# A change to a kernel

A Trainium2 kernel in raw Bass. Each change is traced through the code before it is run; then its result is given, and at the end why.

## The inputs

From the reference program:

~~~python
D_MODEL = 1024
BATCH = 1
SEQ = 256
DEPTH = 1
LRU_WIDTH = 1024
LRU_HEADS = 16
LRU_HEAD_DIM = LRU_WIDTH // LRU_HEADS
LRU_CONV = 4
LRU_C = 8.0
HYENA_WIDTH = 1024
HYENA_ORDER = 2
HYENA_CONV = 3
FILTER_EMB = 33
FILTER_BANDS = (FILTER_EMB - 1) // 2
FILTER_HIDDEN = 64
DECAY_FAST = 0.3
DECAY_SLOW = 1.5
DECAY_TARGET = 1e-2
N_BRANCHES = 2
IN_COLS = 2 * LRU_WIDTH + (HYENA_ORDER + 1) * HYENA_WIDTH + N_BRANCHES * D_MODEL
N_EXPERTS = 16
CAPACITY_FACTOR = 2
D_FF_EXPERT = 2 * D_MODEL
EPS = 1e-6
DEPTH_2 = 2
CHUNK = 64
N_MEM = 256
HEAD_DIM = 64
A_HEADS = 6
A_WIDTH = A_HEADS * HEAD_DIM
A_DECAY_LORA = 32
A_ICLR_LORA = 32
A_VRES_LORA = 32
A_GATE_LORA = 64
A_GN_EPS = 64e-5
A_PROJ = 3 * A_WIDTH + A_DECAY_LORA + A_ICLR_LORA + A_GATE_LORA
B_HEADS = 6
B_WIDTH = B_HEADS * HEAD_DIM
B_PREV_CHUNKS = 8
B_BAND = (B_PREV_CHUNKS + 1) * CHUNK
REL_MAX = 256
N_REL = CHUNK - 1 + REL_MAX + 1
C_GROUPS = 4
C_GROUP_DIM = 64
C_WIDTH = C_GROUPS * C_GROUP_DIM
X_HEADS = 4
def setup_inputs(seed=0):
    out = dict(first_inputs(seed))
    for name, value in second_inputs(seed + 1).items():
        if name != "x":
            out[name + "_2"] = value
    return out
def setup_inputs(seed=0):
    import zlib
    import numpy as np
    out = dict(_drawn_inputs(seed))
    spreads = {}
    factors = {'g_mix': 3.905,
     'lru_b_r': 8.0,
     'lru_b_i': 8.0,
     'conv_b_b': 8.0,
     'filt_b1': 5.806,
     'filt_b2': 2.816,
     'filt_freq': 8.0,
     'g_ffn': 3.399,
     'g_final': 4.459,
     'a_k_k_2': 8.0,
     'a_gn_b_2': 6.207,
     'b_q_gain_2': 5.756,
     'b_k_gain_2': 5.164,
     'norm_cross_2': 4.269,
     'norm_mem_2': 2.908,
     'x_q_gain_2': 4.378,
     'x_k_gain_2': 4.433}
    for name, (base, spread) in spreads.items():
        noise = np.random.default_rng([zlib.crc32(name.encode()), seed]).standard_normal(out[name].shape)
        drawn = base * np.exp(spread * noise) if base else spread * noise
        out[name] = __import__('jax').numpy.asarray(drawn.astype(out[name].dtype))
    for name, factor in factors.items():
        out[name] = (out[name] * factor).astype(out[name].dtype)
    return out
~~~

## The kernel

This version passes the check below. Parts that the changes do not touch are left out, as marked.

~~~python
import math
from contextlib import ExitStack
import numpy as np
import concourse.bass as bass
from concourse import mybir
F32 = mybir.dt.float32
F32R = mybir.dt.float32r
ALU = mybir.AluOpType
ACT = mybir.ActivationFunctionType
AXX = mybir.AxisListType.X
P = 128
T = 256
TT = T // P
D = 1024
KD = D // P
SLOT = 2048
RING = 4
ERING = 16
ESLOTS = 24
# ... lines 20 to 33 left out
def param_columns():
    cols, at = {}, 0
    sizes = [("g_mix", 8), ("conv_a_w", 32), ("conv_a_b", 8), ("lru_b_r", 16), ("lru_b_i", 16),
             ("lru_lambda", 16), ("conv_b_w", 72), ("conv_b_b", 24), ("filt_b1", 1), ("filt_b2", 1),
# ... lines 38 to 50 left out
    cols, at = {}, 0
# ... lines 52 to 57 left out
def constants():
# ... lines 59 to 91 left out
                          inv.reshape(4, P, T).transpose(1, 0, 2).reshape(P, 4 * T)], axis=1)
    f4 = np.float32
    tt = np.linspace(0.0, 1.0, T, dtype=f4)[:, None]
    w = f4(2.0 * math.pi / T) * np.arange(T, dtype=f4)[:, None]
    f = np.linspace(1e-4, 15, 16, dtype=f4)[None, :]
    z = np.concatenate([tt, np.cos(w * f), -np.sin(w * f)], axis=-1)
# ... lines 98 to 108 stand in the diff
    after = []
    def ffn(l, which):
        for f in range(FSTEPS + 1):
            if f < FSTEPS:
                after.append(((which, l, "gate", f), f, f"{which}_wi", (l, f)))
                after.append(((which, l, "up", f), f, f"{which}_wi", (l, FSTEPS + f)))
            if f:
                after.append(((which, l, "down", f - 1), f - 1, f"{which}_wo", (l, f - 1)))
# ... lines 117 to 123 left out
    return plan, moe, after
class Banks:
    def __init__(self, plan, banks, sems):
        self.banks, self.sems, self.reader, self.count, self.at = banks, sems, [], [], {}
        seen = {"act": 0, "dve": 0, None: 0}
        for g, (key, reader) in enumerate(plan):
            seen[reader] += 1
            self.at[key] = g
            self.reader.append(reader)
            self.count.append(seen[reader])
        self.next = 0
    def bank(self, key):
        return self.banks[self.at[key] % 4]
    def was_read(self, eng, key):
        g = self.at[key]
        eng.wait_ge(self.sems[self.reader[g]], self.count[g])
    def claim(self, pe, key):
        g = self.at[key]
        assert g == self.next, (key, g, self.next)
        self.next += 1
        if g >= 4 and self.reader[g - 4]:
            pe.wait_ge(self.sems[self.reader[g - 4]], self.count[g - 4])
# ... lines 146 to 154 stand in the diff
        for f in range(FSTEPS):
            plan.append(((which, l, "gate", f), "dve"))
            plan.append(((which, l, "up", f), "dve"))
    for l in range(LAYERS):
        ffn(l, "ffn1")
        for part, count, reader in (("mix_in", 11, "dve"), ("mix_out", 4, "dve"), ("x_q", 4, "dve"),
                                    ("x_o", 4, "dve")):
            plan += [(((part, l), i), reader) for i in range(count)]
        ffn(l, "ffn2")
    return plan
def small_plan():
    plan = []
# ... lines 167 to 179 stand in the diff
        for tt in range(TT):
            for half in range(2):
                for d in range(2):
                    add("dve", "taps", n, tt, half, d)
        for m in range(4):
            for half in range(2):
# ... lines 186 to 201 left out
    for l in range(LAYERS):
# ... lines 203 to 220 left out
        for kind in range(3):
            for i in range(2):
                add("act", "lora", l, kind, i)
# ... lines 224 to 260 left out
def program(nc, A, out):
    ctx = ExitStack()
    with ctx:
# ... lines 264 to 270 left out
        def S(name):
            if name not in sems:
                sems[name] = ctx.enter_context(nc.semaphore(name))
            return sems[name]
# ... lines 275 to 280 left out
        sq = sb("sq", [P, KD, T])
# ... lines 282 to 292 left out
        psd = [ctx.enter_context(nc.psum_tensor(f"psd{i}", [P, 512], F32)) for i in range(4)]
        psx = [ctx.enter_context(nc.psum_tensor(f"psx{i}", [P, 512], F32)) for i in range(4)]
        def at(kib, *shape, parts=P):
            n = math.prod(shape)
            v = scr[0:parts, int(kib * 256):int(kib * 256) + n]
            assert kib * 256 + n <= SCR
            names = " ".join("abcd"[:len(shape)])
            return v if len(shape) == 1 else v.rearrange(
                f"p ({names}) -> p {names}", **{k: s for k, s in zip("abcd", shape)})
        def pc(name, i=0, lo=0, hi=P):
            return par[lo:hi, PCOL[name] + i:PCOL[name] + i + 1]
# ... lines 304 to 308 left out
        plan, MOE, after = stream_plan()
        AFTER = MOE + EXPERTS * ESLOTS
        SN = {(k, i): n for n, (k, i, _, _) in enumerate(plan)}
        SN.update({(k, i): AFTER + n for n, (k, i, _, _) in enumerate(after)})
        dense_slots = [n for n in range(AFTER + len(after)) if not MOE <= n < AFTER]
        dense_at = {n: j for j, n in enumerate(dense_slots)}
# ... lines 315 to 324 left out
        d_read = {"act": S("dense_read_act"), "dve": S("dense_read_dve")}
        x_read = {"act": S("small_read_act"), "dve": S("small_read_dve")}
        DB = Banks(dense_plan(), psd, d_read)
        XB = Banks(small_plan(), psx, x_read)
        def slot_of(key):
            return SN[key if key in SN else (key, key[3])]
        def d_ready(eng, key):
            eng.wait_ge(slots_done, slot_of(key) + 1)
            return DB.bank(key)
        def x_ready(eng, *key):
            eng.wait_ge(x_done, XB.at[key] + 1)
            return XB.bank(key)
# ... lines 337 to 349 left out
        def cut_ahead(cutter, key):
            n = slot_of(key)
            last = max(s for s in dense_slots if (s < MOE) == (n < MOE))
            cutter.upto(min(dense_slots[min(dense_at[n] + 2, len(dense_slots) - 1)], last))
        def prime(cutter, key):
            cutter.upto(dense_slots[dense_at[slot_of(key)] + 1])
        def m2(bank):
            return bank[:, :].rearrange("p (m t) -> p m t", m=2)
# ... lines 358 to 363 left out
        def x_made(eng, part, l, i):
            if part == "g_final":
                eng.wait_ge(h_ready, 4 * NORMS.index(part) + i + 1)
            elif part in ("moe_acc", "ffn1", "ffn2"):
                XB.was_read(eng, (part, i) if l is None else (part, l, i))
            else:
                DB.was_read(eng, (part if l is None else (part, l), i))
        def hx_at(kib, *shape):
            n = math.prod(shape)
            names = " ".join("abcd"[:len(shape)])
            return hx[:, int(kib * 256):int(kib * 256) + n].rearrange(
# ... lines 375 to 381 stand in the diff
        filt_w, zT = rstd, at(72, T, parts=33)
        gated = at(88, 8, T)
        h_tok, onehot = at(0, TT, D), at(8, TT, EXPERTS, CAP)
        weighted, PT, xs = at(12, TT, 4, CAP), at(13, T), at(14, KD, CAP)
        aff, lg, slots = at(15, TT, 16), at(15.25, TT, 16), at(15.5, TT, 16)
        sg_e, act_e, actT, ye = at(16, 512), at(18, 512), at(20, 4, P), at(22, 2, 512)
# ... lines 388 to 391 left out
        mem_n, kv_w = (x, sq), at(32, SLOT)
        kv_st, k_sq, k_rs, k_gain = at(26, 512), at(28, 2, T), at(30, T), at(15.75, LAYERS, 2)
        kv = nc.dram_tensor("kv", (LAYERS, 8, P, 512), F32, kind="Internal").ap()
# ... lines 395 to 401 left out
        MATS = {n: [at(63 + 1.5 * (2 * i + p), HP, P) for p in range(2)] for i, n in enumerate(
# ... lines 403 to 406 left out
        sqf = sq[:, :, :].rearrange("p a t -> p (a t)")
# ... lines 408 to 427 left out
        def _(pe):
            act_halves = (h_hi, h_lo)
            def done(ins):
                ins.then_inc(x_done, 1)
# ... lines 432 to 438 left out
            def three(o, w, a, start, stop, **kw):
                for i, (u, v) in enumerate(((0, 0), (0, 1), (1, 0))):
                    mm = pe.matmul(o, w[u], a[v], start=start and i == 0, stop=stop and i == 2, **kw)
                return mm
            def norm(g, first=0, last=4):
                q = NORMS.index(g)
                b = XB.bank(("norm", g)) if first else XB.claim(pe, ("norm", g))
                if g in SUMMED:
                    pe.wait_ge(squares_summed, SUMMED.index(g) + 1)
                    for k in range(2):
                        mm = pe.matmul(b[:, 0:T], ones, squares_of.get(g, sq)[:, k, :], start=(k == 0), stop=(k == 1))
                    done(mm)
                    return
                for k in range(2 * first, 2 * last):
                    if k % 2 == 0:
                        pe.wait_ge(sq_ready, 4 * q + k // 2 + 1)
                    mm = pe.matmul(b[:, 0:T], ones, squares_of.get(g, sq)[:, k, :], start=(k == 0), stop=(k == KD - 1),
                                   skip_group_check=True)
                if last == 4:
                    done(mm)
            def then_norm(key, g, ready, rhs=act_halves):
                for i in range(4):
                    dense((key, i), rhs, ready=None if i else ready)
# ... lines 462 to 464 left out
            def dense(key, rhs=act_halves, g=None, ready=None, tiles=2):
                b = m2(DB.claim(pe, key))
                w = cut(slot_of(key), k=KD)
                for m in range(tiles):
                    for k in range(KD):
                        if g is not None and m == 0 and k % 2 == 0:
                            pe.wait_ge(h_ready, 4 * NORMS.index(g) + k // 2 + 1)
                        if ready and m == 0 and k % 2 == 0:
                            pe.wait_ge(S(ready[0]), ready[1] + k // 2 + 1)
                        if m == 0 and k == KD // 2:
                            rest_cut(slot_of(key))
                        c = slice(m * P, (m + 1) * P)
                        mm = three(b[:, m, :], [v[:, k, c] for v in w], [v[:, k, :] for v in rhs],
                                   k == 0, k == KD - 1)
                mm.then_inc(slots_done, 1)
            def ffn(which, l):
                for f in range(FSTEPS + 1):
                    if f < FSTEPS:
                        dense((which, l, "gate", f), g=f"norm_{which}{l}" if f == 0 else None)
                        if f == 0:
                            norm(f"norm_{which}{l}")
                        dense((which, l, "up", f))
                    e = f - 1
                    if f:
# ... lines 489 to 493 left out
                        def down(i, dt):
                            c = slice(dt * P, (dt + 1) * P)
# ... lines 496 to 506 left out
                        else:
                            rest_cut(n)
                            for dt in range(KD):
                                for i in range(2):
                                    mm = down(i, dt)
                                if dt % 2:
                                    done(mm)
# ... lines 514 to 517 left out
            for i in range(4):
                dense(("a_x", i), g="g_mix" if i == 0 else None)
            def conv_turn(part, i):
                DB.was_read(pe, ("hy_" + part, i))
                b = XB.claim(pe, ("hy_tr", part, i))
                for tt in range(TT):
                    for m in range(2):
# ... lines 525 to 557 stand in the diff
            done(pe.matmul(b[0:64, 0:T], filt_w[0:33, 0:64], zT, start=True, stop=True))
            dense(("w_a_out", 1))
            dense(("w_a_out", 2))
            pe.wait_ge(S("filt_sin"), 1)
            b = XB.claim(pe, ("filt", 1))
            done(pe.matmul(b[0:64, 0:T], filt_w[0:64, 64:128], sq[0:64, 1, :], start=True, stop=True))
            dense(("w_a_out", 3))
            pe.wait_ge(S("filt_sin"), 2)
            pe.wait_ge(S("dft_in"), 16)
            for n in range(2):
                pe.wait_ge(S(f"w3_in{n}"), 16)
                for tt in range(TT):
                    for half in range(2):
                        for d in range(2):
                            b = XB.claim(pe, ("taps", n, tt, half, d))
                            done(pe.matmul(b[:, :], sq[0:64, 2, tt * P:(tt + 1) * P], w3h[:, d, half, :],
                                           start=True, stop=True))
                pe.wait_ge(S("taps_ready"), n + 1)
                for m in range(4):
                    src = taps_s if m < 2 else taps_d
                    for half in range(2):
# ... lines 579 to 582 left out
                        done(mm)
                if n:
                    pe.wait_ge(S("z_tok"), 4)
                for half in range(2):
                    for f in range(2):
                        for im in range(2):
                            b = XB.claim(pe, ("spec_u", n, half, f, im))
                            m = 2 * im + f
                            for tt in range(TT):
                                mm = pe.matmul(b[:, :], fwd[:, tt, m * P:(m + 1) * P],
                                               v_tok[:, tt, half * 512:(half + 1) * 512],
                                               start=(tt == 0), stop=(tt == 1))
                            done(mm)
                pe.wait_ge(S("spec_y"), 4 * (n + 1))
                for i in range(4):
# ... lines 598 to 608 left out
                    done(mm)
            pe.wait_ge(S("z_cut"), 1)
            for i in range(4):
                dense(("w_b_out", i))
            then_norm("w_o", "g_ffn", ("merged", 0), (mn_hi, mn_lo))
# ... lines 614 to 617 left out
            done(mm)
# ... lines 619 to 626 left out
            done(mm)
            for tt in range(TT):
                for i in range(2):
# ... lines 630 to 632 left out
                    done(mm)
            for i in range(4):
                DB.claim(pe, ("moe", i))
# ... lines 636 to 654 left out
            def expert(pair, e, keys):
                first = e * ESLOTS
# ... lines 657 to 675 left out
                mm.then_inc(S("turned"), 1)
# ... lines 677 to 721 left out
            for l in range(LAYERS):
# ... lines 723 to 740 left out
                key = (("mix_in", l), 10)
# ... lines 742 to 791 left out
                for kind, (r, n) in enumerate(((0, 32), (32, 32), (64, 64))):
                    pe.wait_ge(S("lora_act"), 2 * l + 1 + (kind == 2))
# ... lines 794 to 962 left out
                for i in range(4):
                    dense((("x_o", l), i), (mn_hi, mn_lo), ready=None if i else ("xo_cut", 4 * l))
                ffn("ffn2", l)
        @block.scalar
        def _(act):
            def read(ins):
                ins.then_inc(x_read["act"], 1)
            def copy(o, i):
                return act.activation(o, i, ACT.Copy)
            def cut_weights(j, n):
                act.wait_ge(land[n % RING], 16 * (j // RING + 1))
                words = KD * P if n in half_slot else SLOT
                for half in range(2):
                    c = slice(half * words // 2, (half + 1) * words // 2)
# ... lines 977 to 979 left out
            def cut_act(src, hi, ready=None):
# ... lines 981 to 985 left out
                copy(hi, src).then_inc(S("act_hi_cut"), 1)
            ffn_pieces = [0]
            def cut_acts(src, hi, pieces_=range(4), mid=None):
                for i in pieces_:
                    two = slice(2 * i, 2 * i + 2)
                    cut_act(src[:, two, :], hi[:, two, :])
                if mid:
                    mid()
            def norm(g, part=None, l=None, src=None, hi=h_hi, each=None, between=None, before_cut=None, mid=None):
# ... lines 995 to 998 left out
                for i in range(4):
# ... lines 1000 to 1003 left out
                    act.activation(sq[:, 2 * i:2 * i + 2, :], src[:, 2 * i:2 * i + 2, :],
# ... lines 1005 to 1013 left out
            def late_norm(g, part, l, first, early, each=None, hi=h_hi):
                for i in range(4):
# ... lines 1016 to 1018 left out
                    two = slice(2 * i, 2 * i + 2)
                    act.activation(late_sq[:, two, :], x[:, two, :], ACT.Square).then_inc(sq_ready, 1)
# ... lines 1021 to 1024 left out
                prime(cutter, first)
                b = x_ready(act, "norm", g)
                read(act.activation(rstd[:, :], b[:, 0:T], ACT.Sqrt, bias=eps_col, scale=1.0 / D))
            def ffn(which, l):
                for f in range(FSTEPS):
                    cut_ahead(cutter, (which, l, "gate", f))
                    DB.was_read(act, (which, l, "gate", f))
                    act.activation(sg[:, f % 2, :, :], sg[:, f % 2, :, :], ACT.Silu).then_inc(S("silu"), 1)
                    cut_ahead(cutter, (which, l, "up", f))
                    if f > 1:
                        act.wait_ge(slots_done, SN[((which, l, "down", f - 2), f - 2)] + 1)
                    ffn_pieces[0] += 1
                    cut_act(fa[:, f % 2, :, :], fa_hi[:, f % 2, :, :],
                            lambda: act.wait_ge(S("fa_made"), (2 * l + (which == "ffn2")) * FSTEPS + f + 1))
            act.wait_ge(S("x_in"), 16)
            act.wait_ge(S("con_in"), 16)
            norm("g_mix", before_cut=lambda: cutter.upto(0), mid=lambda: prime(cutter, ("a_x", 0)))
# ... lines 1042 to 1056 stand in the diff
                    for i in range(4):
                        b = m2(x_ready(act, "lru", d, kind, i))
                        for m in range(2):
# ... lines 1060 to 1093 stand in the diff
                act.activation(sq[0:64, 1 + i, :], sq[0:64, 1 + i, :], ACT.Sin).then_inc(S("filt_sin"), 1)
            cut_ahead(cutter, ("w_a_out", 3))
            for tt in (0, 1):
                act.activation(decay[:, tt, :], decay[:, 1, :], ACT.Exp,
                               scale=con[:, CCOL["negt"] + tt:CCOL["negt"] + tt + 1])
                act.drain()
            act.drain().then_inc(S("decay"), 1)
            for n in range(2):
                for m in range(4):
                    for half in range(2):
                        b = x_ready(act, "spec_k", n, m, half)
                        read(copy(spec_k[:, m, half * 512:(half + 1) * 512], b[:, :]))
            cut_acts(x2, h_hi)
            for i in range(4):
                cut_ahead(cutter, ("w_b_out", i))
                cut_acts(gated, mn_hi, (i,))
            norm("g_ffn", "w_o", hi=None, each=lambda i: cut_ahead(cutter, ("w_o", i)))
# ... lines 1111 to 1116 left out
            for tt in range(TT):
                for i in range(2):
                    b = x_ready(act, "h_tok", tt, i)
                    read(copy(h_tok[:, tt, i * 512:(i + 1) * 512], b[:, :]))
            act.drain().then_inc(S("kv_stage_free"), 16)
            def expert(pair, e, keys):
                    first = MOE + e * ESLOTS
                    act.wait_ge(slots_done, PAIR * pair + first + 8)
                    act.activation(sg_e, psd[0][:, :], ACT.Silu).then_inc(S("sg_e"), 1)
                    act.wait_ge(S("turned"), 2 * pair + e + 1)
                    copy(actT[:, :, :], psd[0][:, :].rearrange("p (b n) -> p b n", b=4)).then_inc(S("actT"), 1)
# ... lines 1128 to 1131 left out
                    copy(kv_st, psd[0][:, :]).then_inc(S("kv_read"), 1)
                    act.wait_ge(slots_done, PAIR * pair + first + ESLOTS)
                    copy(ye[:, 0, :], psd[2][:, :]).then_inc(S("ye_ready"), 1)
# ... lines 1135 to 1148 left out
            for l in range(LAYERS):
                first = ("ffn1", l, "gate", 0)
                cutter.upto(slot_of(first))
                late_norm(f"norm_ffn1{l}", "ffn2" if l else "g_final", l - 1 if l else None, first, True)
# ... lines 1153 to 1155 left out
                first = (("mix_in", l), 0)
                cutter.upto(slot_of(first))
                late_norm(f"norm_mix{l}", "ffn1", l, first, True)
                for i in range(11):
                    cut_ahead(cutter, (("mix_in", l), i))
                    if 5 <= i < 8:
                        DB.was_read(act, (("mix_in", l), i))
                        act.activation(sq[:, 2 * i - 10:2 * i - 8, :], pb[:, 2 * i:2 * i + 2, :],
# ... lines 1164 to 1192 left out
                act.activation(sq[:, 0:3, :], kk, ACT.Square).then_inc(S("kk_sq"), 1)
# ... lines 1194 to 1197 left out
                act.activation(lo[64:128, :], lo[64:128, :], ACT.Sigmoid).then_inc(S("lora_act"), 1)
# ... lines 1199 to 1240 left out
                act.activation(sq[:, 0:3, :], yy, ACT.Square).then_inc(S("yc_sq"), 1)
# ... lines 1242 to 1272 left out
        def _(dve):
            def read(ins):
                ins.then_inc(x_read["dve"], 1)
            def dread(ins):
                ins.then_inc(d_read["dve"], 1)
            def tt_(o, a, b, op):
                return dve.tensor_tensor(o, a, b, op)
# ... lines 1280 to 1292 left out
            def low(src, hi, lo, i, flag):
                two = slice(2 * i, 2 * i + 2)
                cut_act(src[:, two, :], hi[:, two, :], lo[:, two, :]).then_inc(S(flag), 1)
            def cut_acts(src, flag=None, pieces_=range(4)):
                dve.drain().then_inc(S("act_made"), len(pieces_))
                for i in pieces_:
                    two = slice(2 * i, 2 * i + 2)
# ... lines 1300 to 1302 left out
            def norm(g, dst=None, src=None, halves_=(h_hi, h_lo), before_cut=None, mid=None):
# ... lines 1304 to 1307 left out
                dst = h if dst is None else dst
                if before_cut:
                    before_cut()
                for i in range(5):
                    if i < 4:
                        for k in (2 * i, 2 * i + 1):
                            ins = dve.scalar_tensor_tensor(out=dst[:, k, :], in0=src[:, k, :], scalar=pc(g, k),
                                                           in1=rstd[:, :], op0=ALU.mult, op1=ALU.mult)
                        ins.then_inc(S("act_made") if halves_ else h_ready, 1)
                    if i and halves_:
                        two = slice(2 * i - 2, 2 * i)
                        cut_act(dst[:, two, :], *(v[:, two, :] for v in halves_)).then_inc(h_ready, 1)
                if mid:
                    mid()
            def late_norm(g, evict, first, early, halves_=(h_hi, h_lo)):
# ... lines 1323 to 1332 left out
                prime(cutter, first)
                XB.was_read(dve, ("norm", g))
                dve.reciprocal(rstd[:, :], rstd[:, :])
                dve.drain()
            def ffn(which, l, g=None, first=None):
                for f in range(FSTEPS):
                    step = (2 * l + (which == "ffn2")) * FSTEPS + f + 1
                    cut_ahead(cutter, (which, l, "gate", f))
                    b = m2(d_ready(dve, (which, l, "gate", f)))
                    dread(tt_(sg[:, f % 2, :, :], b, by_token, ALU.mult))
                    cut_ahead(cutter, (which, l, "up", f))
                    b = m2(d_ready(dve, (which, l, "up", f)))
# ... lines 1345 to 1355 left out
                if g:
                    cutter.upto(slot_of(first))
                    late_norm(g, evict, first, True)
# ... lines 1359 to 1369 left out
            norm("g_mix", before_cut=lambda: cutter.upto(0), mid=lambda: prime(cutter, ("a_x", 0)))
# ... lines 1371 to 1393 left out
            def conv(b, dst, taps, centre, w, bias):
                b = m2(b)
                order = [centre] + [j for j in range(taps) if j != centre]
                for j in order:
                    o = j - centre
                    for m in range(2):
                        if o == 0:
                            ins = dve.tensor_scalar(dst[m], b[:, m, :], w(j, m), bias(m), ALU.mult, ALU.add)
                        else:
                            a0, a1 = max(0, -o), T - max(0, o)
                            ins = dve.scalar_tensor_tensor(out=dst[m][:, a0:a1], in0=b[:, m, a0 + o:a1 + o],
                                                           scalar=w(j, m), in1=dst[m][:, a0:a1],
                                                           op0=ALU.mult, op1=ALU.add)
                    if j != order[-1]:
                        dve.drain()
                dread(ins)
            for i in range(4):
                cut_ahead(cutter, ("a_x", i))
# ... lines 1412 to 1466 stand in the diff
                dread(tt_(gated[:, 2 * i:2 * i + 2, :], b, gs[:, 2 * i:2 * i + 2, :], ALU.mult))
            DB.was_read(dve, ("gates", 7))
            for i in range(2):
                gate_a(2 * i)
                b = x_ready(dve, "filt", i)[0:64, 0:T]
                v, k = sq[0:64, 1 + i, :], sq[0:64, 3, :]
                read(dve.tensor_scalar(v, b, pc(f"filt_b{i + 1}", 0, 0, 64), pc("filt_freq", i, 0, 64),
# ... lines 1474 to 1487 left out
            f0, f1 = (sq[:, i:i + 2, :].rearrange("p a t -> p (a t)") for i in (4, 6))
            dve.wait_ge(S("bias_in"), 16)
            for n in range(2):
                for tt in range(TT):
                    for half in range(2):
                        cs = slice(half * 512, (half + 1) * 512)
                        for d, dst in ((0, f0), (1, f1)):
                            b = x_ready(dve, "taps", n, tt, half, d)
                            read(tt_(dst, b[:, :], decay[:, tt, cs], ALU.mult))
# ... lines 1497 to 1505 left out
                XB.was_read(dve, ("spec_k", n, 3, 1))
                for half in range(2):
                    cs = slice(half * 512, (half + 1) * 512)
# ... lines 1509 to 1521 left out
                for i in range(4):
                    b = x_ready(dve, "inv", n, i)
                    if n == 0:
                        tt, cs = i // 2, slice((i % 2) * 512, (i % 2 + 1) * 512)
                        read(tt_(v_tok[:, tt, cs], b[:, :], x1_tok[:, tt, cs], ALU.mult))
                    else:
                        read(tt_(x2[:, 2 * i:2 * i + 2, :], m2(b), x2[:, 2 * i:2 * i + 2, :], ALU.mult))
                if n == 0:
                    dve.drain().then_inc(S("z_tok"), 4)
            cut_acts(x2, "z_cut")
            for i in range(4):
                cut_ahead(cutter, ("w_b_out", i))
                b = m2(d_ready(dve, ("w_b_out", i)))
                two = slice(2 * i, 2 * i + 2)
                dread(tt_(sq[:, two, :], b, gs[:, KD + 2 * i:KD + 2 * i + 2, :], ALU.mult))
                dve.drain()
                tt_(gated[:, two, :], gated[:, two, :], sq[:, two, :], ALU.add).then_inc(S("act_made"), 1)
                low(gated, mn_hi, mn_lo, i, "merged")
            for i in range(4):
                cut_ahead(cutter, ("w_o", i))
                b = m2(d_ready(dve, ("w_o", i)))
                two = slice(2 * i, 2 * i + 2)
                dread(tt_(x[:, two, :], b, x[:, two, :], ALU.add))
# ... lines 1545 to 1582 left out
            def expert(pair, e, keys):
                first = MOE + e * ESLOTS
# ... lines 1585 to 1591 left out
                dve.wait_ge(slots_done, PAIR * pair + first + 16)
# ... lines 1593 to 1596 left out
                dve.wait_ge(slots_done, PAIR * pair + first + ESLOTS)
# ... lines 1598 to 1616 left out
            for l in range(LAYERS):
                if l == 0:
                    first = ("ffn1", l, "gate", 0)
# ... lines 1620 to 1706 left out
                for dst, a_, b_ in ((be, aa, e2), (kt, k_, e2), (rt, r_, e1)):
                    tt_(dst[:, :, :], a_, b_, ALU.mult).then_inc(S("rw_scaled"), 1)
                rows = [slice(64 * p, 64 * p + 64) for p in range(2)]
                for tt in range(TT):
# ... lines 1711 to 1756 left out
                    for c in range(4):
                        b = tri(x_ready(dve, "S", l, tt, c), 64)
                        for q in range(HP):
                            end = tt * P + (c + 1) * CH - 1
                            ins = dve.scalar_tensor_tensor(out=Xs[:, c + 1, q, :], in0=b[:, q, :],
# ... lines 1762 to 1775 left out
                for j in range(HP):
                    dve.scalar_tensor_tensor(out=e1[:, j, :], in0=r_[:, j, :], scalar=pc(f"a_r_k{l}", j),
# ... lines 1778 to 1780 left out
                for i in range(2):
                    XB.was_read(dve, ("var", l, i))
                    dve.reciprocal(al[:, 2 * i:2 + i, :], al[:, 2 * i:2 + i, :])
                dve.drain()
                for j in range(HP):
                    dve.scalar_tensor_tensor(out=yy[:, j, :], in0=yy[:, j, :], scalar=pc(f"a_gn_g{l}", j),
                                             in1=al[:, j, :], op0=ALU.mult, op1=ALU.mult)
                for i in range(2):
                    b, m = m2(x_ready(dve, "bonus", l, i)), 2 - i
                    two = slice(2 * i, 2 * i + m)
                    read(tt_(e2[:, two, :], b[:, 0:m, :], v_[:, two, :], ALU.mult))
                dve.drain()
                for j in range(HP):
                    dve.scalar_tensor_tensor(out=yy[:, j, :], in0=yy[:, j, :], scalar=pc(f"a_gn_b{l}", j),
# ... lines 1795 to 1798 left out
                cut_ahead(cutter, (("mix_out", l), 0))
                def evict(part, i):
                    cut_ahead(cutter, ((part, l), i))
                    b = m2(d_ready(dve, ((part, l), i)))
                    two = slice(2 * i, 2 * i + 2)
                    dread(tt_(x[:, two, :], b, x[:, two, :], ALU.add))
                late_norm(f"norm_cross{l}", lambda i: evict("mix_out", i), (("x_q", l), 0), True, (mn_hi, mn_lo))
                for i in range(4):
                    cut_ahead(cutter, (("x_q", l), i))
                    b = m2(d_ready(dve, (("x_q", l), i)))
                    dread(tt_(xq[:, 2 * i:2 * i + 2, :], b, by_token, ALU.mult))
                XB.was_read(dve, ("xnorm", l, "q", 0))
# ... lines 1811 to 1843 left out
        def _(pool):
            def load(dst, src, flag):
                pool.dma_start(dst, src).then_inc(S(flag), 16)
            def sum_squares(g):
                s, q = squares_of.get(g, sq), 4 * NORMS.index(g)
                pool.wait_ge(sq_ready, q + 2)
                pool.tensor_tensor(s[:, 0:2, :], s[:, 0:2, :], s[:, 2:4, :], ALU.add)
                pool.wait_ge(sq_ready, q + 4)
                pool.tensor_tensor(s[:, 4:6, :], s[:, 4:6, :], s[:, 6:8, :], ALU.add)
                pool.drain()
                pool.tensor_tensor(s[:, 0:2, :], s[:, 0:2, :], s[:, 4:6, :], ALU.add)
# ... lines 1855 to 1860 stand in the diff
            load(filt_w[0:64, 64:128], A["filt_w2"], "filt_in")
            load(decay[:, 1, :], A["deltas"].broadcast_to([P, D]), "filt_in")
            load(at(0, 8 * T), A["dft"], "dft_in")
            pool.wait_ge(S("lru_out"), 4)
            load(at(8, 2 * D, parts=1), A["filt_bias"], "bias_in")
            w3 = A["filt_w3"].rearrange("i (n d h c) -> n i d h c", n=2, d=2, h=2)
# ... lines 1867 to 1872 left out
            DB.was_read(pool, ("w_b_out", 3))
            pool.wait_ge(S("mem_in"), 16)
            for i in range(4):
                two = mem[:, 2 * i:2 * i + 2, :]
                pool.tensor_tensor(mem_sq[:, min(i, 1), :, :], two, two, ALU.mult)
# ... lines 1878 to 1886 left out
            for l in range(LAYERS):
                for k in range(KD):
                    pool.tensor_scalar(mem_n[l][:, k, :], mem[:, k, :], pc(f"norm_mem{l}", k), None, ALU.mult)
            pool.drain().then_inc(S("mem_normed"), 1)
            for l in range(LAYERS):
                sum_squares(f"norm_ffn1{l}")
                DB.was_read(pool, ("ffn1", l, "gate", 0))
# ... lines 1894 to 1900 left out
                DB.was_read(pool, (("mix_in", l), 10))
# ... lines 1902 to 1905 left out
                for step, dst in ((1, wa), (2, wb), (4, wa), (8, wb)):
                    start += step
                    pool.tensor_tensor(dst[:, :, start:], src[:, :, start:], src[:, :, start - step:16 + T - step], ALU.add)
                    pool.drain()
                    tile, half = ((0, 0), (0, 1), (1, 0), (1, 1))[int(math.log2(step))]
                    r = slice(64 * half, 64 * half + 64)
                    inv_n = con[r, CCOL["invcnt"] + tile * T:CCOL["invcnt"] + (tile + 1) * T]
                    pool.tensor_tensor(sq[r, 6 + tile, :], dst[r, tile, 16:16 + T], inv_n, ALU.mult)
                    pool.drain()
                    src = dst
                pool.drain()
                pool.tensor_tensor(up[:, :, 16:16 + T], sq[:, 6:8, :], up[:, :, 16:16 + T], ALU.subtract)
# ... lines 1918 to 1922 left out
                if l:
                    XB.was_read(pool, ("vup", l, 1))
# ... lines 1925 to 1932 left out
                XB.was_read(pool, ("RY", l, 1, HP - 1))
# ... lines 1934 to 1942 left out
        def _(sp):
# ... lines 1944 to 1952 left out
            def expert_slot(s, pair):
                e8, t = 16 * pair + 8 * (s // ESLOTS), s % ESLOTS
                dst = e_ring[s % ERING]
# ... lines 1956 to 1958 left out
                else:
                    src = A["w_down"][bass.ds(e8 + t - 16, 1), :, :, :].rearrange("a i p c -> p (a i) c")
                    dst = dst.rearrange("p (i c) -> p i c", i=2)
                sp.dma_start(dst, src).then_inc(e_land[s % ERING], 16)
# ... lines 1963 to 1994 left out
            for m, (_, _, name, (l, i)) in enumerate(after):
# ... lines 1996 to 2001 left out
                dst = ring[n % RING][:, :]
                if name.endswith("_wo") and name.startswith("ffn"):
                    src = src.rearrange("i p c -> p i c")
                    dst = dst.rearrange("p (i c) -> p i c", i=2)
                elif name == "mix_in" and i == 10:
                    src, dst = src[:, 0:KD * P], dst[:, 0:KD * P]
                sp.dma_start(dst, src).then_inc(land[n % RING], 16)
# ... lines 2009 to 2011 left out
def kernel(**inputs):
# ... lines 2013 to 2026 left out
    order = sorted(PCOL, key=PCOL.get)
# ... lines 2028 to 2036 left out
    bd = np.zeros((2, 64, 2, 2, KD, 2, 64), np.float32)
    pw = np.zeros((LAYERS, 2, 64, 2, 2, 64), np.float32)
    for half in range(2):
        for kind, name in enumerate(("lru_w_r", "lru_w_i")):
# ... lines 2041 to 2049 left out
        "w_in": tiles(a["w_in"][0]), "w_a_out": tiles(a["w_a_out"][0]), "w_b_out": tiles(a["w_b_out"][0]),
        "w_o": tiles(a["w_o"][0]),
# ... lines 2052 to 2080 left out
~~~

## The check

Each version is built for the chip and then run in the instruction-level simulator with its race detector on. The run must end, and the outputs must be finite and agree with the reference within bounds. A version can fail by a data race, a semaphore race, a deadlock, NaN or inf, wrong values, a read of memory that it has not written, or a refusal by the build. The simulator fills memory that was never written with NaN and refuses most reads of bytes that still belong to an earlier tile. The race detector takes semaphore waits and drains, with what follows from them, as order. Queue order serves between TensorE's matmuls and transposes, except in the row-tile case below; on another engine it does not order a compute instruction's write after an earlier compute instruction's read, whatever the distance. It also counts as data races, when nothing orders them, two engines on one PSUM bank and 32-partition quadrant, reads included; two matmuls from different row tiles of one tiling mode into one bank and quadrant; and two Pool instructions in which different Q7 cores both read or both write the same 16 partitions, the cores being counted from each operand's start partition. A wait on an engine's compute instruction covers its earlier compute instructions. Most reads of SBUF or PSUM bytes last written under another tensor's name are refused, padding included.

## Change 1, to the kernel above

~~~diff
--- before.py
+++ after.py
@@ -98,11 +98,19 @@
     lo, hi = math.log(1e-2) / 1.5, math.log(1e-2) / 0.3
     deltas = np.abs(np.linspace(lo, hi, D, dtype=f4))[None, :]
     return {"consts": c, "dft": dft.astype(f4), "zT": np.ascontiguousarray(z.T.astype(f4)), "deltas": deltas.astype(f4)}
+def front_order():
+    order = [("a_x", i) for i in range(4)]
+    for i in range(4):
+        order += [("hy_v", i), ("gates", i)]
+    for i in range(4):
+        order += [("hy_x1", i), ("gates", 4 + i)]
+    return order + [("hy_x2", 0), ("hy_x2", 1), ("a_gate", 0), ("hy_x2", 2), ("a_gate", 1), ("hy_x2", 3),
+                    ("a_gate", 2), ("a_gate", 3)]
 def stream_plan():
     plan = []
-    for part, first, count in (("a_x", 0, 4), ("hy_v", 8, 4), ("hy_x1", 12, 4), ("hy_x2", 16, 4),
-                               ("a_gate", 4, 4), ("gates", 20, 8)):
-        plan += [(part, i, "w_in", first + i) for i in range(count)]
+    column = {"a_x": 0, "a_gate": 4, "hy_v": 8, "hy_x1": 12, "hy_x2": 16, "gates": 20}
+    for part, i in front_order():
+        plan.append((part, i, "w_in", column[part] + i))
     for part in ("w_a_out", "w_b_out", "w_o"):
         plan += [(part, i, part, i) for i in range(4)]
     moe = len(plan)
@@ -146,9 +154,8 @@
         return self.banks[g % 4]
 def dense_plan():
     plan = []
-    for part, count, reader in (("a_x", 4, "dve"), ("hy_v", 4, "dve"), ("hy_x1", 4, "dve"), ("hy_x2", 4, "dve"),
-                                ("a_gate", 4, "act"), ("gates", 8, "act"),
-                                ("w_a_out", 4, "dve"), ("w_b_out", 4, "dve"), ("w_o", 4, "dve")):
+    plan += [(key, "act" if key[0] in ("a_gate", "gates") else "dve") for key in front_order()]
+    for part, count, reader in (("w_a_out", 4, "dve"), ("w_b_out", 4, "dve"), ("w_o", 4, "dve")):
         plan += [((part, i), reader) for i in range(count)]
     plan += [(("moe", i), None) for i in range(4)]
     def ffn(l, which):
@@ -167,13 +174,13 @@
     def add(reader, *key):
         plan.append((key, reader))
     add("act", "norm", "g_mix")
-    for part in ("v", "x1"):
-        for i in range(4):
-            add("act", "hy_tr", part, i)
-    for d in range(2):
+    for d, part in enumerate(("v", "x1")):
+        add("act", "hy_tr", part, 0)
         for kind in range(2):
             for i in range(4):
                 add("act", "lru", d, kind, i)
+        for i in range(1, 4):
+            add("act", "hy_tr", part, i)
     add("dve", "filt", 0)
     add("dve", "filt", 1)
     for n in range(2):
@@ -375,7 +382,7 @@
                 f"p ({names}) -> p {names}", **{k: s for k, s in zip("abcd", shape)})
         xa, ga, gs = at(0, 8, T), at(8, 8, T), at(16, 16, T)
         v_tok, x1_tok, x2 = at(32, TT, D), at(40, TT, D), at(48, 8, T)
-        bd, lr, li, le, lh = at(56, 4, 8, P), at(72, 8, T), at(80, 8, T), at(88, 8, T), sq
+        bd, lr, li, le, lh = at(56, 4, 8, P), at(72, 8, T), at(80, 8, T), at(88, 8, T), ga
         w3h, decay, taps_s, taps_d = at(56, 2, 2, 512, parts=64), at(64, TT, D), hx_at(0, TT, D), hx_at(8, TT, D)
         spec_k, spec_y = at(72, 4, D), hx_at(0, 4, D)
         fwd, inv = at(0, TT, 2 * T), at(4, 4, T)
@@ -525,33 +532,27 @@
                         mm = pe.transpose(b[:, (2 * tt + m) * P:(2 * tt + m + 1) * P],
                                           sq[:, 2 * (i % 2) + m, tt * P:(tt + 1) * P], ident)
                 done(mm)
-            turns = [(part, i) for part in ("v", "x1") for i in range(4)]
-            for n, (part, i) in enumerate(turns):
-                dense(("hy_" + part, i))
-                if n:
-                    conv_turn(*turns[n - 1])
-            dense(("hy_x2", 0))
-            conv_turn(*turns[-1])
-            for i in range(1, 4):
-                dense(("hy_x2", i))
-            def lru_gates(d):
-                for kind in range(2):
-                    for i in range(4):
-                        b = m2(XB.claim(pe, ("lru", d, kind, i)))
-                        for m in range(2):
-                            mm = pe.matmul(b[:, m, :], bd[:, 2 * d + kind, 2 * i + m, :], xa[:, 2 * i + m, :],
-                                           start=True, stop=True)
-                        done(mm)
-            pe.wait_ge(S("bd_in"), 16)
-            DB.was_read(pe, ("a_x", 3))
-            lru_gates(0)
-            for i in range(4):
-                dense(("a_gate", i))
-            for i in range(2):
-                dense(("gates", i))
-            lru_gates(1)
-            for i in range(2, 8):
-                dense(("gates", i))
+            def lru_gates(d, kind):
+                for i in range(4):
+                    b = m2(XB.claim(pe, ("lru", d, kind, i)))
+                    for m in range(2):
+                        mm = pe.matmul(b[:, m, :], bd[:, 2 * d + kind, 2 * i + m, :], xa[:, 2 * i + m, :],
+                                       start=True, stop=True)
+                    done(mm)
+            for d, part in enumerate(("v", "x1")):
+                for i in range(4):
+                    dense(("hy_" + part, i))
+                    if i == 1:
+                        lru_gates(d, 1)
+                    dense(("gates", 4 * d + i))
+                    conv_turn(part, i)
+                    if i == 0:
+                        if d == 0:
+                            pe.wait_ge(S("bd_in"), 16)
+                            DB.was_read(pe, ("a_x", 3))
+                        lru_gates(d, 0)
+            for key in front_order()[20:]:
+                dense(key)
             dense(("w_a_out", 0), ready=("lru_out", 0))
             b = XB.claim(pe, ("filt", 0))
             pe.wait_ge(S("filt_in"), 64)
@@ -1042,15 +1043,21 @@
             act.wait_ge(S("lam_abs"), 1)
             act.activation(tiny[:, 16:32], tiny[:, 0:16], ACT.Exp, scale=-1.0).then_inc(S("lam_exp"), 1)
             cut_ahead(cutter, ("a_x", 3))
-            for part, dst in (("v", v_tok), ("x1", x1_tok)):
-                for i in range(4):
-                    cut_ahead(cutter, ("hy_" + part, i))
-                    b = x_ready(act, "hy_tr", part, i)
-                    read(copy(dst[:, :, i * 256:(i + 1) * 256], b[:, :].rearrange("p (t c) -> p t c", t=TT)))
-            cut_ahead(cutter, ("hy_x2", 3))
             act.wait_ge(S("lru_c"), 1)
             act.wait_ge(S("par_in"), 16)
-            def lru(d, first, second):
+            def gates(i):
+                b = d_ready(act, ("gates", i))
+                act.activation(gs[:, 2 * i:2 * i + 2, :], m2(b), ACT.Sigmoid).then_inc(d_read["act"], 1)
+            def turned(part, i):
+                b = x_ready(act, "hy_tr", part, i)
+                dst = v_tok if part == "v" else x1_tok
+                read(copy(dst[:, :, i * 256:(i + 1) * 256], b[:, :].rearrange("p (t c) -> p t c", t=TT)))
+            def front(part, d, i):
+                cut_ahead(cutter, ("hy_" + part, i))
+                cut_ahead(cutter, ("gates", 4 * d + i))
+                gates(4 * d + i)
+                turned(part, i)
+            def lru(d, part):
                 if d:
                     act.wait_ge(S("lru_scan"), 1)
                 for kind, (dst, bias) in enumerate(((lr, "lru_b_r"), (li, "lru_b_i"))):
@@ -1060,34 +1067,37 @@
                             c = 2 * i + m
                             ins = act.activation(dst[:, c, :], b[:, m, :], ACT.Sigmoid, bias=pc(bias, 8 * d + c))
                         read(ins)
-                act.drain()
+                    cut_ahead(cutter, (("hy_" + part, 1), ("gates", 4 * d + 1))[kind])
+                gates(4 * d + 1)
+                turned(part, 1)
                 for c in range(KD):
                     act.activation(le[:, c, :], lr[:, c, :], ACT.Exp, scale=tiny[:, 48 + 8 * d + c:49 + 8 * d + c])
-                cut_ahead(cutter, first)
+                    if c == 3:
+                        cut_ahead(cutter, ("hy_" + part, 2))
                 act.drain()
                 for c in range(KD):
                     act.activation(lr[:, c, :], lr[:, c, :], ACT.Exp, scale=tiny[:, 32 + 8 * d + c:33 + 8 * d + c])
+                    if c == 3:
+                        cut_ahead(cutter, ("gates", 4 * d + 2))
                 act.drain().then_inc(S("lru_exp"), 1)
-                cut_ahead(cutter, second)
+                gates(4 * d + 2)
+                turned(part, 2)
+                cut_ahead(cutter, ("hy_" + part, 3))
                 act.wait_ge(S("lru_neg"), d + 1)
                 act.activation(le[:, :, :], le[:, :, :], ACT.Sqrt, bias=1.0).then_inc(S("lru_mult"), 1)
-            def gates(i):
-                if i < 7:
-                    cut_ahead(cutter, ("gates", i))
-                b = d_ready(act, ("gates", i))
-                act.activation(gs[:, 2 * i:2 * i + 2, :], m2(b), ACT.Sigmoid).then_inc(d_read["act"], 1)
-            lru(0, ("a_gate", 0), ("a_gate", 1))
-            for i in range(4):
-                cut_ahead(cutter, ("a_gate", i))
-                b = d_ready(act, ("a_gate", i))
-                act.activation(ga[:, 2 * i:2 * i + 2, :], m2(b), ACT.Gelu_apprx_tanh).then_inc(d_read["act"], 1)
-            for i in range(2):
-                gates(i)
-            lru(1, ("gates", 2), ("gates", 3))
-            for i in range(2, 8):
-                gates(i)
+                cut_ahead(cutter, ("gates", 4 * d + 3))
+                gates(4 * d + 3)
+                turned(part, 3)
+            for d, part in enumerate(("v", "x1")):
+                front(part, d, 0)
+                lru(d, part)
+            for key in front_order()[20:]:
+                cut_ahead(cutter, key)
+                if key[0] == "a_gate":
+                    act.wait_ge(S("lru_sum"), 1)
+                    two = slice(2 * key[1], 2 * key[1] + 2)
+                    act.activation(ga[:, two, :], m2(d_ready(act, key)), ACT.Gelu_apprx_tanh).then_inc(d_read["act"], 1)
             cut_acts(le, h_hi)
-            cut_ahead(cutter, ("gates", 7))
             for i in range(2):
                 cut_ahead(cutter, ("w_a_out", 2 * i))
                 act.wait_ge(S("filt_red"), i + 1)
@@ -1412,55 +1422,67 @@
                 conv(d_ready(dve, ("a_x", i)), [xa[:, 2 * i + m, :] for m in range(2)], 4, 2,
                      lambda j, m: pc("conv_a_w", 8 * j + 2 * i + m), lambda m: pc("conv_a_b", 2 * i + m))
             tr = []
-            for part, base in (("v", 0), ("x1", 8), ("x2", 16)):
-                for i in range(4):
-                    cut_ahead(cutter, ("hy_" + part, i))
-                    b = d_ready(dve, ("hy_" + part, i))
-                    if part == "x2":
-                        dst = [x2[:, 2 * i + m, :] for m in range(2)]
-                    else:
-                        dst = [sq[:, 2 * (i % 2) + m, :] for m in range(2)]
-                        if len(tr) > 1:
-                            x_ready(dve, "hy_tr", *tr[-2])
-                        tr.append((part, i))
-                    conv(b, dst, 3, 1, lambda j, m: pc("conv_b_w", 24 * j + base + 2 * i + m),
-                         lambda m: pc("conv_b_b", base + 2 * i + m))
-            def lru(d, *cuts):
-                cut_ahead(cutter, cuts[0])
+            def hyena(part, i):
+                base = {"v": 0, "x1": 8, "x2": 16}[part]
+                cut_ahead(cutter, ("hy_" + part, i))
+                b = d_ready(dve, ("hy_" + part, i))
+                if part == "x2":
+                    dst = [x2[:, 2 * i + m, :] for m in range(2)]
+                else:
+                    dst = [sq[:, 2 * (i % 2) + m, :] for m in range(2)]
+                    if len(tr) > 1:
+                        x_ready(dve, "hy_tr", *tr[-2])
+                    tr.append((part, i))
+                conv(b, dst, 3, 1, lambda j, m: pc("conv_b_w", 24 * j + base + 2 * i + m),
+                     lambda m: pc("conv_b_b", base + 2 * i + m))
+            def lru(d, part):
+                hyena(part, 3)
                 dve.wait_ge(S("lru_exp"), d + 1)
                 dve.tensor_scalar(le[:, :, :], le[:, :, :], 1.0, -1.0, ALU.min, ALU.mult)
-                tt_(li[:, :, :], li[:, :, :], xa, ALU.mult)
                 dve.drain()
                 first = 0 if d == 0 else T - 1
                 dve.memset(le[:, :, first:first + 1], 0.0)
                 dve.drain().then_inc(S("lru_neg"), 1)
-                cut_ahead(cutter, cuts[1])
+                cut_ahead(cutter, ("gates", 4 * d + 3))
+                if d == 0:
+                    hyena("x1", 0)
+                else:
+                    hyena("x2", 0)
                 dve.wait_ge(S("lru_mult"), d + 1)
+                dve.wait_ge(S("lru_in"), d + 1)
                 tt_(li[:, :, :], li[:, :, :], le[:, :, :], ALU.mult)
                 dve.drain()
+                if d == 0:
+                    cut_ahead(cutter, ("gates", 4))
+                else:
+                    hyena("x2", 1)
                 for c in range(KD):
-                    if c == KD // 2:
-                        cut_ahead(cutter, cuts[2])
+                    if c == KD // 2 and d:
+                        cut_ahead(cutter, ("a_gate", 0))
                     if d == 0:
                         dve.tensor_tensor_scan(lh[:, c, :], lr[:, c, :], li[:, c, :], 0.0, ALU.mult, ALU.add)
                     else:
                         dve.tensor_tensor_scan(le[:, c, ::-1], lr[:, c, ::-1], li[:, c, ::-1], 0.0,
                                                ALU.mult, ALU.add)
                 dve.drain().then_inc(S("lru_scan"), 1)
-            lru(0, ("a_gate", 1), ("a_gate", 2), ("a_gate", 3))
-            cut_ahead(cutter, ("gates", 1))
-            lru(1, ("gates", 2), ("gates", 3), ("gates", 4))
-            cut_ahead(cutter, ("gates", 5))
-            DB.was_read(dve, ("a_gate", 3))
+            for d, part in enumerate(("v", "x1")):
+                for i in range(d, 3):
+                    hyena(part, i)
+                    cut_ahead(cutter, ("gates", 4 * d + i))
+                lru(d, part)
             tt_(le[:, :, :], lh[:, :, :], le[:, :, :], ALU.add)
-            dve.drain()
+            dve.drain().then_inc(S("lru_sum"), 1)
+            hyena("x2", 2)
+            cut_ahead(cutter, ("a_gate", 1))
+            hyena("x2", 3)
+            cut_ahead(cutter, ("a_gate", 2))
+            cut_ahead(cutter, ("a_gate", 3))
             for i in range(4):
                 two = slice(2 * i, 2 * i + 2)
+                DB.was_read(dve, ("a_gate", i))
                 tt_(le[:, two, :], le[:, two, :], ga[:, two, :], ALU.mult).then_inc(S("act_made"), 1)
-            cut_ahead(cutter, ("gates", 6))
             for i in range(4):
                 low(le, h_hi, h_lo, i, "lru_out")
-            cut_ahead(cutter, ("gates", 7))
             def gate_a(i):
                 cut_ahead(cutter, ("w_a_out", i))
                 b = m2(d_ready(dve, ("w_a_out", i)))
@@ -1855,6 +1877,10 @@
                 pool.drain().then_inc(squares_summed, 1)
             d_ready(pool, ("a_x", 0))
             load(bd[:, :, :, :], A["lru_bd"].rearrange("p (s c n) -> p s c n", s=4, c=KD), "bd_in")
+            for d in range(2):
+                pool.wait_ge(S("lru_exp"), d + 1)
+                pool.tensor_tensor(li[:, :, :], li[:, :, :], xa, ALU.mult)
+                pool.drain().then_inc(S("lru_in"), 1)
             pool.wait_ge(S("lru_scan"), 2)
             load(zT, A["zT"], "filt_in")
             load(filt_w[0:33, 0:64], A["filt_w1"], "filt_in")
~~~

### Trace

1. Hunks in order.
 - `front_order` and `stream_plan`: the `w_in` slot order.
 - `dense_plan`: psd bank order and readers.
 - `small_plan`: psx order.
 - `lh` moves from `sq` to `ga` (8..16 KiB of scratch).
 - PE loops: interleaved dense, conv turns and LRU gates.
 - ACT: `front`, `lru`, `gates`, `turned` and the tail; one `act.drain()` is removed.
 - DVE: `hyena` and `lru` interleaved; new `lru_sum`; the `li * xa` product is removed.
 - Pool: takes that product, with new semaphore `lru_in`.

2. Slots: a_x 0-3, v0 4, g0 5, v1 6, g1 7, v2 8, g2 9, v3 10, g3 11, x1_0 12, g4 13, up to x1_3 18, g7 19, x2_0 20, x2_1 21, ag0 22, x2_2 23, ag1 24, x2_3 25, ag2 26, ag3 27. `front_order()[20:]` begins at x2_0, since 4+8+8=20. PE issues v_i, then `gates` 4d+i, then the tail, so the `assert g == self.next` in `claim` holds on the dense side.

3. Small order: norm 0, tr v0 1, lru kind 0 2-5, kind 1 6-9, tr v1..v3 10-12, tr x1_0 13, lru 14-21, tr x1_1..3 22-24. PE: i=0 runs `conv_turn`, then `lru_gates(d, 0)`; i=1 runs dense, `lru_gates(d, 1)`, gates, `conv_turn`. That is the same sequence.

4. Do reader counts follow the reading order? ACT dense reads go gates 0..7, then a_gate 0..3, as planned. ACT small reads go tr 0, eight lru, tr 1..3. DVE dense reads go v0,v1,v2, v3 in `lru`, x1_0 in `lru(0)`, x1_1, x1_2 (range(1,3)), x1_3, x2_0, x2_1, x2_2, x2_3. All match, so every `claim` and `was_read` count names the right read, and each bank has one reader at a time.

5. Removed `act.drain()`: `Exp` reads `lr`, which kind 0 wrote on the same engine. The Trainium skill's VectorE page warns that queue order alone does not make a same-engine read-after-write safe, and the check asks for a wait. Is there one? PE's claims 6-9 wait for ACT reads 2-5, exactly the kind 0 `read(ins)` increments. ACT then waits `x_ready(act, "lru", d, 1, 3)`, index 9, which follows PE's wait on read 5. The chain ACT write, x_read, PE, x_done, ACT wait orders `lr`. For d=1, indices 18-21 wait 14-17 likewise. The remaining drain still separates reading `lr` from overwriting it.

6. Pool product: `pool.wait_ge(S("lru_exp"), d + 1)`, and `lru_exp` sits on `act.drain()`, after the `li` sigmoids. `xa` was written by DVE; PE's `DB.was_read(pe, ("a_x", 3))` precedes the gate matmuls, whose results ACT waited for, so order follows to Pool. Both operands start at partition 0 and lie in SBUF. DVE multiplies `li` by `le` only after `lru_in`, which rides a Pool drain. ACT overwrites `li` for d=1 after `lru_scan` 1, which follows DVE's wait on `lru_in` 1. The dft load over `xa` is issued after Pool's drain and `lru_scan` 2.

7. `lh` in `ga`: the d=0 scan writes 8..16 KiB; DVE sums, drains and raises `lru_sum`; every gelu into `ga` waits for `lru_sum` 1. DVE then waits `DB.was_read(dve, ("a_gate", i))` for the two rows it reads. The bias load at 8 KiB follows `lru_out` 4. Closed.

8. `sq` now serves only the transposes. v2 reuses rows 0,1 after `tr[-2]` = v0; x1_0 after v2; x1_1 after v3. Each wait is on PE's last transpose of those rows. The filter uses `sq` after `filt`, behind all turns.

9. `le`: d=1 `Exp` follows `lru_scan` 1, hence the d=0 `li*le`. The d=1 scan writes `le` after the drain that follows its read. Before `le` is summed there is the scan drain; before the gate product, the sum's drain.

10. Deadlock. The cutter's internals are left out; take the harsher reading, that cutting n+2 may need slot n done and that DVE's cut may need ACT's cut of the same slot.
 - First trip: DVE before conv v1 needs cut 8; ACT makes it after the kind 0 reads, which need only v0 and the turn of v0. DVE before conv v2 needs cut 10; ACT makes it in the `le` loop after turning v1.
 - Middle: DVE before conv v3 needs cut 12, which ACT makes after turning v2, ahead of `act.wait_ge(S("lru_neg"), 1)`. DVE then gives `lru_neg`; its cuts 13 and 14 come after ACT's `Sqrt`, which needs nothing further. DVE's cut 15 needs ACT's `front("x1", 1, 0)`, which precedes ACT's wait on `lru_scan`.
 - d=1: DVE's cut 20 before conv x1_3 is made by ACT after turning x1_2, ahead of `lru_neg` 2. Cuts 22 and 23 are made in ACT's tail. Is cut 24, called at c == 4 of the scan, behind `lru_sum`? No: ACT calls `cut_ahead(cutter, key)` for ag0 before that wait. DVE then finishes the scan and raises `lru_sum`.
 - Tail: bank 22 is freed by gelu 0 before ag2 at 26, bank 23 by conv x2_2 before ag3. No cycle appears.

11. `h_hi` is rewritten by ACT's `cut_acts(le, h_hi)` after the last gelu, whose `d_ready` covers slot 27, the last dense reader. `h_lo` is rewritten by DVE after `was_read` of a_gate 3, which implies the same.

12. `v_tok` for PE's `spec_u`: `taps` claims 27 and 28 wait reads 23 and 24, the last turns, covering earlier ACT copies. `gs` is read after `DB.was_read(dve, ("gates", 7))`, still in place. zT over `lr` and decay over `bd` wait `lru_scan` 2, behind every reader of both. `lru_c` is now awaited earlier, but every ACT step it can need is printed before it; its producer, in lines left out, is not among the changed DVE lines.

13. Riskiest is the dropped drain before `Exp` reads `lr`, closed by PE's claims feeding `x_ready` on kind 1; next is cut-ahead deadlock, which the trips did not produce. The remaining doubt is the unseen cutter. The forecast is a pass.

Verdict before the run: it passes the check (chance of passing: 84 in 100).

### Result

The version passed the check. It also gave the right result on a Trainium2 chip.

## Why change 1 passed

A near version deadlocked:

~~~text
DeadlockException: Deadlock detected!
simulate(): machine quiescent with 22 timeline(s) still parked — deadlock:
  Core 0: ACT waits for PE, PE waits for ACT.
  The program has branches, so an instruction said to be still to come may never run.
  Core 0: ACT is stuck at I-14308 (EventSemaphore, just before kernel.py:977): slots_done (Sem122) is 6 and must be >= 7. PE I-451 (Matmult, kernel.py:448) would add 1, but comes 52 instructions after I-396, where PE is stuck; 307 more instructions would add to it.
[cut]
~~~

From that version to this one:

~~~diff
--- before.py
+++ after.py
@@ -533,15 +533,16 @@
                                           sq[:, 2 * (i % 2) + m, tt * P:(tt + 1) * P], ident)
                 done(mm)
-            def lru_gates(d):
-                for kind in range(2):
-                    for i in range(4):
-                        b = m2(XB.claim(pe, ("lru", d, kind, i)))
-                        for m in range(2):
-                            mm = pe.matmul(b[:, m, :], bd[:, 2 * d + kind, 2 * i + m, :], xa[:, 2 * i + m, :],
-                                           start=True, stop=True)
-                        done(mm)
+            def lru_gates(d, kind):
+                for i in range(4):
+                    b = m2(XB.claim(pe, ("lru", d, kind, i)))
+                    for m in range(2):
+                        mm = pe.matmul(b[:, m, :], bd[:, 2 * d + kind, 2 * i + m, :], xa[:, 2 * i + m, :],
+                                       start=True, stop=True)
+                    done(mm)
             for d, part in enumerate(("v", "x1")):
                 for i in range(4):
                     dense(("hy_" + part, i))
+                    if i == 1:
+                        lru_gates(d, 1)
                     dense(("gates", 4 * d + i))
                     conv_turn(part, i)
@@ -550,5 +551,5 @@
                             pe.wait_ge(S("bd_in"), 16)
                             DB.was_read(pe, ("a_x", 3))
-                        lru_gates(d)
+                        lru_gates(d, 0)
             for key in front_order()[20:]:
                 dense(key)
@@ -1062,6 +1063,4 @@
                 for kind, (dst, bias) in enumerate(((lr, "lru_b_r"), (li, "lru_b_i"))):
                     for i in range(4):
-                        if i == 2:
-                            cut_ahead(cutter, (("hy_" + part, 1), ("gates", 4 * d + 1))[kind])
                         b = m2(x_ready(act, "lru", d, kind, i))
                         for m in range(2):
@@ -1069,4 +1068,5 @@
                             ins = act.activation(dst[:, c, :], b[:, m, :], ACT.Sigmoid, bias=pc(bias, 8 * d + c))
                         read(ins)
+                    cut_ahead(cutter, (("hy_" + part, 1), ("gates", 4 * d + 1))[kind])
                 gates(4 * d + 1)
                 turned(part, 1)
@@ -1092,8 +1092,8 @@
                 front(part, d, 0)
                 lru(d, part)
-            act.wait_ge(S("lru_sum"), 1)
             for key in front_order()[20:]:
                 cut_ahead(cutter, key)
                 if key[0] == "a_gate":
+                    act.wait_ge(S("lru_sum"), 1)
                     two = slice(2 * key[1], 2 * key[1] + 2)
                     act.activation(ga[:, two, :], m2(d_ready(act, key)), ACT.Gelu_apprx_tanh).then_inc(d_read["act"], 1)
~~~

The most fragile place is the LRU gate exchange, where PE and ACT trade psx banks while ACT also cuts weights. `lru` entries of d=0 take indices 2-9, and claim g waits for the read of g-4.

In the near version PE issued both kinds before dense `hy_v` 1 (slot 6). ACT called `cut_ahead` for `hy_v` 1 at kind 0, i == 2, after reads 2 and 3 only. That cuts slot 8. The message's wait, `slots_done` 6 needing 7, means slot 6 must be done first. PE was likely parked at claim 8, which needs read 4, ahead of slot 6. ACT waits for PE and PE for ACT.

Here `lru_gates(d, 0)` claims 2-5, whose latest need is read 1, and dense `hy_v` 1 follows before `lru_gates(d, 1)`. ACT calls `cut_ahead(cutter, (("hy_" + part, 1), ("gates", 4 * d + 1))[kind])` only after all four reads of a kind, so slot 6 can finish and claims 6-9 find reads 2-5 made.

The moved `lru_sum` wait likely removes a second cycle (not run alone): DVE's cut 24 needs slot 22, which ACT cuts in its tail.

The rule is the code's `claim`, plus the message's wait.

The trace in hindsight. The forecast was right. Step 10 decided it, with step 5's chain of claims 6-9 on reads 2-5. Step 10's first trip has false words: kind 0 reads "need only v0 and the turn of v0". In PE's order they also follow dense `gates` 0 (slot 5), the `bd_in` wait and the read of `a_x` 3; the conclusion stands. That trip did not set the psx claims beside slot 6, where the near version locked. Step 10's cut 24 check correctly met the other risk. Step 10 assumed the left-out cutter's rule; the message supports slot n done before cut n+2 on ACT. Step 12's `lru_c` rested on left-out lines. The pass settles both doubts for this order.

To carry over. When a weight cut is placed among reads of a four-bank ring, check that the dense slot its wait needs is issued before any claim that needs a read coming after the cut.
